# A change to a kernel

A Trainium2 kernel in raw Bass. Each change is traced through the code before it is run; then its result is given, and at the end why.

## The inputs

From the reference program:

~~~python
D_MODEL = 1024
BATCH = 1
SEQ = 256
DEPTH = 1
CTX_LEN = 256
GRID_W = 64
EPS = 1e-6
ATT_HEADS = 8
ATT_KV_HEADS = 2
ATT_GROUP = ATT_HEADS // ATT_KV_HEADS
HEAD_DIM = 128
ROPE_PAIRS_PER_AXIS = HEAD_DIM // 4
ROPE_THETA = 10000.0
Q_BLOCK = 128
GLA_HEADS = 4
GLA_DK = 64
GLA_DV = 128
GLA_RANK = 16
GLA_TAU = 16.0
GLA_CHUNK = 64
HY_WIDTH = 512
HY_ORDER = 2
HY_BANDS = 16
HY_EMB = 1 + 2 * HY_BANDS
HY_FFN = 64
HY_DECAY_SLOW = -math.log(1e-2) / 1.5
HY_DECAY_FAST = -math.log(1e-2) / 0.3
N_EXPERTS = 16
N_GROUPS = 4
EXPERTS_PER_GROUP = N_EXPERTS // N_GROUPS
TOP_K = 2
D_EXPERT = 512
N_BRANCH = 3
ATT_Q_W = ATT_HEADS * HEAD_DIM
ATT_KV_W = ATT_KV_HEADS * HEAD_DIM
GLA_K_W = GLA_HEADS * GLA_DK
GLA_V_W = GLA_HEADS * GLA_DV
KV_SPLITS = (ATT_KV_W, ATT_KV_W, GLA_K_W, GLA_V_W, 2 * GLA_RANK)
REST_SPLITS = (ATT_Q_W, GLA_K_W, GLA_V_W, 3 * HY_WIDTH, N_BRANCH * D_MODEL)
N_KV_COLS = sum(KV_SPLITS)
N_IN = N_KV_COLS + sum(REST_SPLITS)
DEPTH_2 = 2
PLE_DIM = 256
def setup_inputs(seed=0):
    out = dict(first_inputs(seed))
    for name, value in second_inputs(seed + 1).items():
        if name != "x":
            out[name + "_2"] = value
    return out
def setup_inputs(seed=0):
    import zlib
    import numpy as np
    out = dict(_drawn_inputs(seed))
    spreads = {}
    factors = {'q_norm_g': 8.0,
     'k_norm_g': 8.0,
     'gla_ba': 8.0,
     'gla_norm_g': 5.134,
     'hy_conv_b': 4.454,
     'hy_pos_b1': 8.0,
     'hy_sin_freq': 8.0,
     'hy_pos_b2': 5.719,
     'hy_decay': 2.85,
     'ab_q_norm_2': 8.0,
     'ab_kv_norm_2': 8.0,
     'c_subln_2': 8.0,
     'ffn_conv_b_2': 8.0}
    for name, (base, spread) in spreads.items():
        noise = np.random.default_rng([zlib.crc32(name.encode()), seed]).standard_normal(out[name].shape)
        drawn = base * np.exp(spread * noise) if base else spread * noise
        out[name] = jnp.asarray(drawn.astype(out[name].dtype))
    for name, factor in factors.items():
        out[name] = (out[name] * factor).astype(out[name].dtype)
    return out
~~~

## The kernel

This version passes the check below. Parts that the changes do not touch are left out, as marked.

~~~python
from collections import namedtuple
from contextlib import ExitStack
import math
import numpy as np
import concourse.bass as bass
from concourse import mybir
F32 = mybir.dt.float32
I32 = mybir.dt.int32
F32R = mybir.dt.float32r
ALU = mybir.AluOpType
ACT = mybir.ActivationFunctionType
AX = mybir.AxisListType
# ... lines 13 to 16 left out
EPS = 1e-6
# ... lines 18 to 20 left out
RAW = 5
RAW_FIRST = 3
WS = 3
AHEAD = 2
PIECE = 2048
# ... lines 26 to 32 left out
Q = (4, 5, 6, 7)
S = (2, 3)
FFN_BLOCKS = [(0, 512), (512, 512), (1024, 512), (1536, 512), (2048, 512), (2560, 256)]
# ... lines 36 to 83 left out
    at, n = {}, 0
    for k in small:
        at[k] = (n, out[k].shape[1])
# ... lines 87 to 130 left out
class Book:
    def __init__(self, sem):
        self.sem = sem
        self.value, self.level, self.banks, self.used = {}, {}, {}, {}
# ... lines 135 to 138 left out
    def at(self, *label):
        if not self.final and label not in self.value:
            return self.of(label[0]), 0, 0
        return self.of(label[0]), self.value[label], self.level[label]
    def bank(self, *label):
        return self.banks.get(label, 0)
# ... lines 145 to 158 left out
    def landed(self, i):
        s, n, _ = self.place(i)
        return self.sem(f"raw{s}"), 16 * n
# ... lines 162 to 165 left out
    def before(self, i):
# ... lines 167 to 172 left out
    def up(self, *label, by=1):
        b, s = self.book, SHARED.get(label[0], label[0])
        b.count[s] = b.count.get(s, 0) + by
        b.value[label], b.level[label] = b.count[s], self.pieces()
        return b.of(label[0]), by
    def wait_ge(self, sem, value, level=0):
        self.ahead(level)
        if value > self.seen.get(id(sem), 0):
            self.seen[id(sem)] = value
            self.eng.wait_ge(sem, value)
# ... lines 183 to 187 left out
class Memory:
    def __init__(self, nc, ctx, D, out):
        self.D, self.out = D, out
        def sb(name, cols, dt=F32):
            return ctx.enter_context(nc.sbuf_tensor(name, [128, cols], dt))
        self.raw = [sb(f"raw{i}", PIECE) for i in range(RAW - 1)]
        spare = nc.sbuf_base
        self.raw.append(sb(f"raw{RAW - 1}", PIECE))
# ... lines 196 to 200 left out
        self.mod = sb("mod", 96)[:, :].rearrange("p (m c) -> p m c", c=2)
# ... lines 202 to 204 left out
        at = nc.sbuf_base
        self.arena = sb("arena", ARENA)
        self.pairs = nc.alloc_sbuf_tensor_at("pairs", [128, ARENA], F32R, offset=at)
        self.bank = [ctx.enter_context(nc.psum_tensor(f"bank{i}", [128, 512], F32)) for i in range(8)]
# ... lines 209 to 221 left out
    def cols(self, name, n):
        if name not in self.stat_at:
            o = sum(k for _, k in self.stat_at.values())
            assert o + n <= 640
            self.stat_at[name] = (o, n)
        o, n = self.stat_at[name]
        return self.stat[:, o:o + n]
    def C(self, name):
        o, n = CAT[name]
        return self.cst[:, o:o + n]
    def vcol(self, name, i=0, n=1):
        return self.vec[:, VOFF[name] + i:VOFF[name] + i + n]
    def lay_out(self):
        f, pair = self.f, self.pair
        self.YHY = f(0, 1024, 4)
        self.HL = pair(1024, 8, "HL")
# ... lines 238 to 252 left out
        self.AB = [self.raw[RAW_FIRST + o][:, :].rearrange("p (i d n) -> p i d n", i=2, d=2) for o in range(2)]
        self.XN, self.FX = f(15392, 2048, 2), self.raw[RAW_FIRST][:, :].rearrange("p (i n) -> p i n", i=8)
# ... lines 255 to 258 left out
        self.TP = f(23584, 512)
        self.T1a = f(7712, 2048, 8)
        self.YATT = self.T1a
        self.HR = pair(9760, 8, "HR")
        self.KTa, self.VVa, self.QTa = f(13856, 1024, 2), f(14880, 1024, 4), f(15904, 2048, 8)
        self.RQa = [f(17952, 512), f(7712, 512)]
# ... lines 265 to 270 stand in the diff
        self.KE = f(9760, 2048).rearrange("p (i d f) -> p i d f", i=4, d=2)
        self.SS = f(11808, 2048).rearrange("p (d j c v) -> p d j c v", d=2, j=2, c=4)
        self.GKT, self.GKK, self.GV = f(13856, 1024, 2), f(14880, 1024, 4), f(15904, 2048, 4)
        self.GA, self.GQ, self.LA = f(17952, 512), f(18464, 512, 2), f(18976, 2048, 4)
        self.AT = [f(18976, 512), f(19488, 512)]
        self.RQg, self.RRg = f(20000, 512), f(20512, 512)
# ... lines 277 to 280 left out
        self.MT = self.raw[RAW_FIRST][:, :].rearrange("p (i n) -> p i n", i=8)
        self.BGh = self.raw[RAW - 1][:, 0:1024].rearrange("p (i n) -> p i n", i=4)
# ... lines 283 to 309 left out
        self.P = self.pairs[:, 20424:21192].rearrange("p (i n) -> p i n", i=2)
# ... lines 311 to 313 left out
        self.IDX = self.cols("idx", 4).bitcast(I32)
# ... lines 315 to 345 left out
def named(op, name, per=2):
    return Op(op.hi, op.lo, lambda k: ("lo", name, k // per))
def tokens_of(X, i):
    return Op(X.hi[:, :, i * 128:i * 128 + 128], X.lo[:, :, i * 128:i * 128 + 128], X.ready)
def tensor_program(K, M, pe):
    P = Program(K, pe)
    at, up, C, D, bank = K.at, P.up, M.C, M.D, M.bank
    turn, held, taken, late, ahead = {}, {}, [0], [], [AHEAD]
    P.pieces = lambda: taken[0] + ahead[0]
    def mm(o, l, r, start, stop):
        return pe.matmul(o, l, r, start=start, stop=stop, skip_group_check=True)
    def mm3(o, l, r, start, stop):
        mm(o, l[0], r[0], start, False)
        mm(o, l[0], r[1], False, False)
        return mm(o, l[1], r[0], False, stop)
    def chain(o, sides):
        for i, (l, r) in enumerate(sides):
            last = mm(o, l, r, i == 0, i == len(sides) - 1)
# ... lines 364 to 366 left out
    def claim(label, free, among=Q):
        turn[among] = turn.get(among, 0) + 1
        b = among[turn[among] % len(among)]
        if b in held:
            P.wait_ge(*at(*held[b]))
        held[b], K.banks[label] = free, b
        return bank[b]
    def take(src, k0, nk, c0, n, raw=False, place=None):
        i = taken[0]
        taken[0] += 1
        if not K.final and i == len(K.stream):
            K.stream.append(Piece(src, k0, nk, c0, n, raw, place))
        if raw:
            P.wait_ge(*K.landed(i))
            return Held(M.raw[K.place(i)[0]][:, 0:nk * n].rearrange("p (k n) -> p k n", k=nk), None, i)
        P.wait_ge(*at("lo_w", i))
        both = M.cut[K.slot(i)]
# ... lines 384 to 386 left out
        K.used[h.n] = label or ("used", h.n)
        inst.then_inc(*up(*K.used[h.n]))
    def group(name, m0, src, c0, nt, Xs, nk, free, width=128, banks=Q, hook=None):
        units = [(j, X) for j in range(nt) for X in Xs]
        n = nt * width
        per = min(PIECE // n, nk)
        outs = []
        for k0 in range(0, nk, per):
            kk = min(per, nk - k0)
            h = take(src, k0, kk, c0, n)
            for i in range((len(units) + 1) // 2):
                m = m0 + 2 * i // len(Xs)
                if k0 == 0:
                    outs.append(claim(("pj", name, m), free(m), banks))
                for u, (j, X) in enumerate(units[2 * i:2 * i + 2]):
                    c = slice(j * width, j * width + width)
                    for k in range(kk):
                        P.wait_ge(*at(*X.ready(k0 + k)))
                        last = mm3(outs[i][0:width, u * 256:u * 256 + 256], (h.hi[:, k, c], h.lo[:, k, c]),
                                   (X.hi[:, k0 + k, :], X.lo[:, k0 + k, :]), k0 + k == 0 and u == 0, k0 + k == nk - 1)
                if k0 + kk == nk and 2 * i + 2 < len(units):
                    last.then_inc(*up("pj", name, m))
            if k0 + kk == nk:
                leave(h, last, "pj", name, m)
            else:
                leave(h, last)
            if hook:
                hook()
    def project(name, src, c0, tiles, Xs, nk, free, width=128, banks=Q, hook=None):
# ... lines 416 to 425 stand in the diff
                for k in range(kp):
                    P.wait_ge(*at(*X.ready(k0 + k)))
                    last = mm3(outs[i // per][:, (i % per) * n:(i % per) * n + n],
                               (X.hi[:, k0 + k, :], X.lo[:, k0 + k, :]), (h.hi[:, k, :], h.lo[:, k, :]),
# ... lines 430 to 439 stand in the diff
            P.wait_ge(*K.load("cst"))
            P.wait_ge(*at("mrow", c))
            if c >= 4:
                P.wait_ge(*at("mod", 0))
            for m in range(4):
                o = 512 * (c % 2) + 128 * m
                last = mm(bank[0][:, 2 * (4 * c + m):2 * (4 * c + m) + 2], M.mrow[0:4, o:o + 128], C("fold")[0:4, :],
                          True, True)
            last.then_inc(*up("modcol", c))
    def mod_chunk(c):
        for k0 in (0, 4):
            h = take(D["w_mod"], k0, 4, 512 * c, 512)
            if k0 == 0:
                o = claim(("modrow", c), ("mrow", c), (1,))
            P.wait_ge(*at("sct"))
            for k in range(4):
                for i, x in enumerate((h.hi, h.lo)):
                    last = mm(o[:, :], M.sct[:, 4 * (k0 + k):4 * (k0 + k) + 128], x[:, k, :],
                              k0 + k == 0 and i == 0, k0 + k == 7 and i == 1)
            if k0:
                leave(h, last, "modrow", c)
            else:
                leave(h, last)
        mod_columns()
        if c not in (4, 5, 10, 11):
            late.append(c)
    def turn_block(key, src, among=Q, parts=1, name=None):
        outs = [claim(("tr", key, j), ("lo", name, j) if name else ("mo", key, j), among) for j in range(4)]
        for i in range(2) if parts == 1 else (0,):
            for j in range(4):
                for b in (i,) if parts == 1 else (0, 1):
                    P.wait_ge(*(at("xn", key, b) if parts == 1 else at("xn", key, b, j // 2)))
                    for t in range(2):
                        m, x = 2 * j + t, t * 256 + b * 128
                        last = turned(outs[j][:, x:x + 128], src[:, b, m * 128:m * 128 + 128])
                if i == 1 or parts == 2:
                    last.then_inc(*up("tr", key, j))
    def rows(key, w, X, nk, r0, tile, ready, first, last_, free, among, order, place=None, label=None):
        def tiles(h, k0, i, q):
            if first and k0 == 0:
                claim(("rw", key, i, q), free(i, q), (among[2 * i + q],))
            for k in range(2):
# ... lines 482 to 484 left out
                last = mm3(bank[among[2 * i + q]][:, :], (X.hi[:, x, t], X.lo[:, x, t]), (h.hi[:, k, c], h.lo[:, k, c]),
# ... lines 486 to 506 left out
    def spread_row(c, among):
        o = claim(("gr", c), ("G", c), among)
# ... lines 509 to 511 left out
        mm(o[:, :], C("fold")[0:5, 0:1].broadcast_to([5, 128]), M.mrow[0:5, x:x + 512], True, True).then_inc(*up("gr", c))
    def norm_sums(key, rq, m, among=S):
        o = claim(("nss", key), ("nn", key), among)
        P.wait_ge(*at("nsq", key))
        for i in range(m):
            last = mm(o[:, i:i + 1], rq[:, 128 * i:128 * i + 128], C("ones")[:, 0:1], True, True)
        last.then_inc(*up("nss", key))
    def norm_spread(key, rr, n):
        P.wait_ge(*at("nro", key))
        P.wait_ge(*at("nrr", key))
        mm(bank[K.bank("nss", key)][:, 0:n], C("ones"), rr, True, True).then_inc(*up("nbc", key))
    def rotate(key, ready, R, src, parts, among=S):
        o = claim(("rot", key), ("rs", key), among)
        P.wait_ge(*at(*ready))
        n = src.shape[1]
        mm(o[0:parts, 0:n], R, src, True, True).then_inc(*up("rot", key))
# ... lines 528 to 531 left out
    mm(o[0:64, 0:256], M.w1[0:33, :], M.pemb[0:33, :], True, True).then_inc(*up("ang", 0))
# ... lines 533 to 535 left out
    mm(o[0:64, 0:256], M.w2[0:64, :], M.hid[0:64, :], True, True).then_inc(*up("ang", 1))
    for o_ in range(2):
        for i in range(2):
            for q in (2 * o_, 2 * o_ + 1):
# ... lines 540 to 542 left out
                mm(o[:, :], M.hid[0:64, i * 128:i * 128 + 128], M.w3[0:64, q * 512:q * 512 + 512], True,
                   True).then_inc(*up("f", i, q))
    def filter_spectrum(o_):
        for j, (c0, s) in enumerate(((0, 0), (128, 0), (256, 1), (384, 1), (640, 0))):
            o = claim(("hf", o_, j), ("HFa" if j < 2 else "HF", o_, j), (2, 3, 4, 5, 6, 7))
            P.wait_ge(*K.load("dft"))
            P.wait_ge(*at("PM", o_))
            chain(o[:, :], [(M.DFf[:, i, c0:c0 + 128], M.PM[o_][:, s, i, :]) for i in range(2)]).then_inc(*up("hf", o_, j))
    def filter_sums(o_):
        o = claim(("hsm", o_), ("hsum", o_), (2, 3, 4, 5, 6, 7))
        P.wait_ge(*at("AB", o_))
        for c in range(4):
            last = chain(o[:, c:c + 1], [(M.AB[o_][:, i, d, 128 * c:128 * c + 128], C("ones")[:, 0:1])
                                         for i in range(2) for d in range(2)])
        last.then_inc(*up("hsm", o_))
    filter_spectrum(0)
    filter_sums(0)
    mod_chunk(0)
    filter_spectrum(1)
    mod_chunk(1)
    mod_chunk(2)
    turn_block("x", M.XN)
    ahead[0] = AHEAD
    mod_chunk(3)
    mod_columns()
# ... lines 568 to 582 stand in the diff
            chain(o[:, :], [(M.DFf[:, i, c0:c0 + 128], M.ZT[:, i, :]) for i in range(2)]).then_inc(*up("xf", o_, j))
    def convolved(o_, c0):
        o = claim(("yb", o_, c0), ("z", o_, c0 + 1))
        P.wait_ge(*K.load("dfti"))
        P.wait_ge(*at("YF", o_, 1))
        for c in (c0, c0 + 1):
# ... lines 589 to 629 stand in the diff
        P.wait_ge(*at("roped", ("ak", h // 4)))
        P.wait_ge(*at("KTa", h // 4))
        P.wait_ge(*at("roped", ("aq", h // 2 * 2)))
        mm(o[:, :], M.QTa[:, h, i * 128:i * 128 + 128], M.KTa[:, h // 4, :], True, True).then_inc(*up("s", "a", u))
    def flip(name, u, E, order):
        o = claim(("pt", name, u), ("PT", name, u), (6 + u % 2,))
        P.wait_ge(*at("en", name, u))
        for j, x in enumerate(order):
            last = turned(o[:, j * 128:j * 128 + 128], E[:, x * 128:x * 128 + 128])
        last.then_inc(*up("pt", name, u))
    def weighed(u):
        h = u // 2
        o = claim(("y", "a", u), ("YA", "a", u), (2 + u % 2,))
        P.wait_ge(*at("VVa", 2))
        P.wait_ge(*at("PT", "a", u))
        c0 = (h // 4) * 128
        chain(o[:, 0:128], [(M.VVa[:, j, c0:c0 + 128], M.PTa[u % 2][:, j * 128:j * 128 + 128])
                            for j in range(4)]).then_inc(*up("y", "a", u))
    for i in range(16 + 3):
        if i < 16:
            scores(i)
        if 2 <= i < 16 + 2:
# ... lines 652 to 657 stand in the diff
    for i in range(4):
        o = claim(("la", i), ("LAm", i))
        P.wait_ge(*at("GA", 0))
        P.wait_ge(*K.load("w2z", 2))
        chain(o[:, :], [(M.GA[96:128, i * 128:i * 128 + 128], M.W2[96:128, :]),
                        (C("ones")[96:97, :], M.W2B[96:97, :])]).then_inc(*up("la", i))
    for i0 in (0, 2):
# ... lines 665 to 671 left out
    project("gq", W, 2336, 2, (HL,), 8, lambda m: ("GQ",))
    for d, name in enumerate(("Tf", "Tb")):
        o = claim(("cum", d), ("EN", d))
        P.wait_ge(*at("LA", 3))
        for j in range(2):
            for i in range(2):
                x, f = j * 256 + i * 128, d * 256 + j * 128
                last = mm(o[:, x:x + 128], M.LA[:, i, f:f + 128], C(name), True, True)
        last.then_inc(*up("cum", d))
    for i in range(4):
        o = claim(("ke", i), ("KEe", i))
        for d in range(2):
            sides = [(C(("SG" if i < 2 else "SF") + "fb"[d]), M.LA[:, i, d * 256:d * 256 + 256])]
            if (i, d) == (2, 0):
                sides.append((C("ones"), M.LA[:, 3, 0:256]))
            if (i, d) == (3, 1):
                sides.append((C("ones"), M.LA[:, 2, 256:512]))
# ... lines 689 to 699 left out
    for n in range(3):
        for d in range(2):
# ... lines 702 to 704 left out
            for j in range(2):
                last = mm(o[:, j * 256:j * 256 + 256], M.KE[r, c // 2, d, j * 128:j * 128 + 128],
                          M.GV[r, c // 2, j * 256:j * 256 + 256], True, True)
            last.then_inc(*up("ss", d, n + 1))
    project("og", W, 2592, 4, (HL,), 8, lambda m: ("OG", m))
    def in_chunks(h):
# ... lines 711 to 714 left out
        for d in range(2):
            for i in range(2):
                x, t = (d * 2 + i) * 128, slice(i * 128, i * 128 + 128)
                last = mm(o[:, x:x + 128], M.EN[p, d, j, t], M.EP[p, d, j, t], True, True)
        last.then_inc(*up("gs", h))
    def gla_out(h):
# ... lines 721 to 723 left out
        if hh == 0:
            claim(("go", j), ("rn", "g", j), (2 + j,))
# ... lines 726 to 728 left out
        for i in range(2):
            for d in range(2):
                mm(o[:, x0 + i * 128:x0 + i * 128 + 128], M.GV[:, i, h * 128:h * 128 + 128], am[:, d, i, :],
# ... lines 732 to 734 left out
        for d in range(2):
            for c in range(4):
                last = mm(o[:, x0 + c * 64:x0 + c * 64 + 64], M.SS[p, d, j, c, :], M.EP[p, d, j, c * 64:c * 64 + 64],
# ... lines 738 to 751 left out
    def branch_gates(t0, steps):
        group("bg", t0, W, 4640 + 128 * t0, 4, (HL,), 8, lambda m: ("BG", m), banks=(6, 7) if t0 < 8 else Q,
              hook=lambda: steps.pop(0)())
# ... lines 755 to 776 left out
    def route():
# ... lines 778 to 782 left out
        last.then_inc(*up("rt"))
    def counts():
# ... lines 785 to 788 left out
        mm(o[:, 8:16], C("SFb"), hot, True, True).then_inc(*up("cnt"))
# ... lines 790 to 849 left out
    def slot_down(u):
        s, e = u // 4, u % 4
        X = M.HDS[u % 2]
# ... lines 853 to 876 left out
    def hidden(e, hook=lambda: None):
# ... lines 878 to 956 left out
    def ffn(i, X):
        wg, wu, wd = (D[n][i] for n in ("ffn_w_gate", "ffn_w_up", "ffn_w_down"))
        def hid(c):
            c0, n = FFN_BLOCKS[c]
            for w, x in ((wg, 0), (wu, 1)):
                per = PIECE // n
# ... lines 963 to 1002 left out
    W = D["ab_w_in"]
    X = named(M.XS, "XS0")
    group("bq", 0, W, 0, 4, (X,), 8, lambda m: ("rn", "bq", m))
    group("bk", 0, W, 512, 4, (X,), 8, lambda m: ("rn", "bk", m),
          hook=(lambda hooks: lambda: hooks.pop(0)())([lambda: turn_group("bq", 0, C("Ra"), M.RNb), lambda: None]))
    token_major("bv", W, 1024, 512, [tokens_of(X, i) for i in range(2)], 8, lambda i: ("VV", "b", i))
    turn_group("bk", 0, C("Ra"), M.RNb)
    for i in range(8 + 3):
        if i < 8:
            p = slice(64 * (i % 2), 64 * (i % 2) + 64)
            P.wait_ge(*at("roped", ("bq", i // 4 * 2)))
            P.wait_ge(*at("roped", ("bk", i // 4 * 2)))
# ... lines 1015 to 1024 left out
        last = mm3(o[0:96, 0:256], (h.hi[:, k, 160:256], h.lo[:, k, 160:256]), (X.hi[:, k, :], X.lo[:, k, :]), k == 0, k == 7)
    leave(h, last, "kr")
    def plain_sums(name, nk):
        o = claim(("ps", name), ("rmsq", name), Q)
        P.wait_ge(*at("sq", name, 0))
        chain(o[:, 0:NT], [(C("ones"), M.CSQ[:, k, :]) for k in range(nk)]).then_inc(*up("ps", name))
# ... lines 1031 to 1062 left out
    for i in range(8 + 3):
        if i < 8:
            P.wait_ge(*at("roped", ("lq", i // 2 * 2)))
# ... lines 1066 to 1075 left out
    W = D["c_w_qkv"]
    X = named(M.XC2, "XC2")
    order = [("cq", 0, 0), ("cq", 4, 512), ("ck", 0, 1024), ("ck", 4, 1536)]
    for n, (name, m0, c0) in enumerate(order):
        hooks = [lambda: None, lambda: None]
        if n:
            before, b0, _ = order[n - 1]
            hooks[0] = lambda before=before, b0=b0: turn_group(before, b0, C("Ra"), M.RNc)
        group(name, m0, W, c0, 4, (X,), 8, lambda m: ("rn", name, m), hook=lambda: hooks.pop(0)())
    blocks = [tokens_of(X, i) for i in range(2)]
# ... lines 1086 to 1098 left out
    for i in range(8 + 5):
        if i < 8:
            P.wait_ge(*at("roped", ("cq", i // 2 * 2)))
            P.wait_ge(*at("roped", ("ck", i // 2 * 2)))
# ... lines 1103 to 1113 left out
def vector_program(K, M, v):
    P = Program(K, v)
    at, up, C, D, w = K.at, P.up, M.C, M.D, P.wait_ge
# ... lines 1117 to 1127 left out
    P.ahead, P.pieces = cut_until, lambda: n_cut[0]
# ... lines 1129 to 1181 left out
    def over_root(key, X, XN, i):
        rs = M.cols(("rs", key), 2)[:, i:i + 1]
# ... lines 1184 to 1191 left out
    TAPS, SKIP = M.cols("taps", 8), M.cols("skip", 8)
    def filter_sums(o):
# ... lines 1194 to 1196 left out
        v.tensor_scalar(TAPS[:, c], M.bank[K.bank("hsm", o)][:, 0:4], EPS, None, ALU.add).then_inc(*up("hsum", o))
        w(*at("hsum", o))
        v.tensor_tensor(SKIP[:, c], TAPS[:, c], M.vcol("hy_skip", 4 * o, 4), ALU.mult).then_inc(*up("v"))
# ... lines 1200 to 1211 left out
    v.tensor_tensor(M.mod[:, 0:16, :], M.bank[0][:, 0:32].rearrange("p (m c) -> p m c", c=2),
                    long(M.vcol("b_mod", 0, 16), 2), ALU.add).then_inc(*up("mod", 0))
    def factors(key, scale, scl, gname):
        v.scalar_tensor_tensor(out=scl, in0=scale, scalar=1.0, in1=M.vcol(gname, 0, 8), op0=ALU.add,
                               op1=ALU.mult).then_inc(*up("scl", key))
    def second_parts(name, F, dst):
        for j in range(4):
            cut_lo(name, j, dst.lo[:, 2 * j:2 * j + 2, :], F[:, 2 * j:2 * j + 2, :], dst.hi[:, 2 * j:2 * j + 2, :])
    filter_sums(1)
    w(*at("mod", 0))
    factors("x", M.mod[:, 8:16, 0], M.cols("scl0", 8), "norm1_g")
    factors("c", M.mod[:, 8:16, 1], M.cols("scl1", 8), "norm1_g")
    second_parts("HL", M.FX, M.HL)
    def conv(m, src, dst, wname, w0, w1, *label):
        v.scalar_tensor_tensor(out=dst[:, 1:256], in0=src[:, 0:255], scalar=M.vcol(wname, w0), in1=dst[:, 1:256],
                               op0=ALU.mult, op1=ALU.add).then_inc(*up("v"))
# ... lines 1228 to 1234 stand in the diff
            for j in range(2):
                m = 4 * c + m0 + j
                conv(m, src[:, j * 256:j * 256 + 256], M.UV[:, m, :], "hy_conv_w", m, 24 + m, "uv", m)
    def products(o):
        for j in range(2):
            R, I = M.XF[:, j, :], M.XF[:, 2 + j, :]
            hf = lambda k: M.HF[:, 512 * (5 * o + k):512 * (5 * o + k) + 512]
# ... lines 1242 to 1245 left out
            if o:
                w(*at("yb", 0, 2))
# ... lines 1248 to 1257 left out
    def gated(o, dst):
        z = M.UV[:, 8:12, :]
        for c0 in (0, 2):
            w(*at("yb", o, c0))
            for c in (c0, c0 + 1):
                src = M.bank[K.bank("yb", o, c0)][:, (c - c0) * 256:(c - c0) * 256 + 256]
                v.scalar_tensor_tensor(out=z[:, c, :], in0=z[:, c, :], scalar=SKIP[:, 4 * o + c:4 * o + c + 1], in1=src,
                                       op0=ALU.mult, op1=ALU.add).then_inc(*up("v"))
# ... lines 1266 to 1278 stand in the diff
        v.reciprocal(rt, rt).then_inc(*up("v"))
        w(*at("v"))
        m = rt.shape[1]
        v.tensor_tensor(rr.rearrange("p (m t) -> p m t", m=m), wide(C("ident"), m), long(rt, 128),
                        ALU.mult).then_inc(*up("nrr", key))
    def normed(key, x, gcol):
        w(*at("nbc", key))
        n = x.shape[1]
        v.scalar_tensor_tensor(out=x, in0=x, scalar=gcol, in1=M.bank[K.bank("nss", key)][:, 0:n], op0=ALU.mult,
                               op1=ALU.mult).then_inc(*up("nn", key))
        w(*at("nn", key))
    def turn_cos(src, dst, cos, n):
        v.tensor_tensor(dst, src.rearrange("p (n t) -> p n t", n=n), wide(cos, n), ALU.mult).then_inc(*up("v"))
    def turn_sin(key, dst, sin, RC, n, lo, hi):
        w(*at("rot", key))
        c3 = RC[lo:hi, 0:n * 256].rearrange("p (n t) -> p n t", n=n)
        src = M.bank[K.bank("rot", key)][lo:hi, 0:n * 256]
        v.tensor_tensor(c3, src.rearrange("p (n t) -> p n t", n=n), wide(sin, n), ALU.mult).then_inc(*up("rs", key))
        w(*at("rs", key))
        v.tensor_tensor(dst, dst, c3, ALU.add).then_inc(*up("roped", key))
    def exponents(name, u, src, g, scale):
        mx, nm = M.cols((name, u, "mx"), g), M.cols((name, u, "nm"), g)
        v.tensor_reduce(mx, src.rearrange("p (g n) -> p g n", g=g), AX.X, ALU.max).then_inc(*up("v"))
        w(*at("v"))
        v.tensor_scalar(nm, mx, -scale, None, ALU.mult).then_inc(*up("nm", name, u))
    def divided(name, u, E, g):
        l = M.cols((name, u, "l"), g)
        n = 512 // g
        v.reciprocal(l, l).then_inc(*up("v"))
        w(*at("v"))
        for i in range(g):
# ... lines 1310 to 1333 stand in the diff
            exponents("a", i, M.bank[K.bank("s", "a", i)][:, :], 1, 128 ** -0.5)
# ... lines 1335 to 1340 stand in the diff
        w(*at("LAm", i))
        w(*at("LAl", i))
        v.tensor_tensor(M.LA[:, i, :], M.LA[:, i, :], M.LW[i % 2], ALU.subtract).then_inc(*up("LA", i))
    for i in range(4):
        w(*at("KEe", i))
        w(*at("GKK", 2))
        v.tensor_tensor(M.KE[:, i, :, :], M.KE[:, i, :, :], wide(M.GKK[:, i, :], 2), ALU.mult).then_inc(*up("KE", i))
    DC = M.cols("decay", 16).rearrange("p (d j c) -> p d j c", d=2, j=2)
# ... lines 1349 to 1359 left out
    for d in range(2):
        c0 = 0 if d == 0 else 3
        w(*at("ss", d, 0))
        b4 = M.bank[K.bank("ss", d, 0)][:, :].rearrange("p (j h v) -> p j h v", j=2, h=2)
        for h in range(2):
            v.tensor_copy(M.SS[64 * h:64 * h + 64, d, :, c0, :],
# ... lines 1366 to 1388 left out
    def gla_normed(j):
        x = M.YGLA[:, 2 * j:2 * j + 2, :]
        normed(("g", j), x.rearrange("p a t -> p (a t)"), M.vcol("gla_norm_g"))
        w(*at("OG", 2))
        v.tensor_tensor(x, x, M.OG[:, 2 * j:2 * j + 2, :], ALU.mult).then_inc(*up("YGLA", j))
    def long_branch(t0):
        for m in (t0, t0 + 2):
            w(*at("BG", m))
            w(*at("pj", "hy", m))
            src = M.bank[K.bank("pj", "hy", m)][:, :].rearrange("p (j t) -> p j t", j=2)
# ... lines 1399 to 1405 left out
    norm_spread(("g", 0), roots[0], M.RRg)
    long_branch(0)
    gla_normed(0)
    norm_spread(("g", 1), roots[1], M.RRg)
# ... lines 1410 to 1429 left out
    v.tensor_tensor(M.mod[:, 24:40, :], M.bank[0][:, 48:80].rearrange("p (m c) -> p m c", c=2),
                    long(M.vcol("b_mod", 24, 16), 2), ALU.add).then_inc(*up("mod", 1))
# ... lines 1432 to 1574 left out
        src = M.bank[2 + u % 2][:, :].rearrange("p (j t) -> p j t", j=4)
# ... lines 1576 to 1610 left out
    def small_operands():
# ... lines 1612 to 1619 left out
        v.tensor_scalar(SLN, M.vcol("c_subln_2"), 1.0 - LAMBDA_INIT, None, ALU.mult).then_inc(*up("v"))
# ... lines 1621 to 1653 left out
        for m0 in range(first, n_groups, 4):
# ... lines 1655 to 1675 left out
    def counted(u):
# ... lines 1677 to 1680 left out
        v.tensor_reduce(M.cols(("b", u, "l"), 2), E.rearrange("p (g n) -> p g n", g=2), AX.X, ALU.add).then_inc(*up("v"))
# ... lines 1682 to 1725 left out
        key = ("ln", i, which)
# ... lines 1727 to 1777 left out
    def activate_ffn(i, c):
        c0, n = FFN_BLOCKS[c]
# ... lines 1780 to 1853 left out
def scalar_program(K, M, a):
    P = Program(K, a)
    at, up, C, D, w = K.at, P.up, M.C, M.D, P.wait_ge
    n_cut = [0]
    def cut_until(level):
        while n_cut[0] < min(level, len(K.stream)):
# ... lines 1860 to 1862 left out
            if not p.raw:
# ... lines 1864 to 1867 left out
                a.activation(M.cut[K.slot(i)][:, 0:n], M.raw[K.place(i)[0]][:, 0:n], ACT.Copy).then_inc(*up("hi_w", i))
    P.ahead, P.pieces = cut_until, lambda: n_cut[0]
    def cut_hi(name, j, hi, src):
        a.activation(hi, src, ACT.Copy).then_inc(*up("hi", name, j))
    def root(key, sums, d, eps, dst):
        a.activation(dst, sums, ACT.Sqrt, scale=1.0 / d,
                     bias=C("eps")[:, EPSILONS.index(eps):EPSILONS.index(eps) + 1]).then_inc(*up("rmsq", key))
# ... lines 1875 to 1885 left out
    def mod_row(c, *before):
        w(*at("modrow", c))
        if before:
            w(*at(*(before if len(before) > 1 else ("modcol", before[0]))))
        a.activation(M.mrow[0:4, 512 * (c % 2):512 * (c % 2) + 512], M.bank[1][0:4, :], ACT.Copy).then_inc(*up("mrow", c))
# ... lines 1891 to 1902 left out
    for i in range(2):
        a.activation(M.dec[:, i, :], M.dcy, ACT.Exp, scale=C("negt")[:, i:i + 1]).then_inc(*up("dec", i))
# ... lines 1905 to 1918 left out
    def roots_of(key, X, i, junk):
        ss, rs = M.cols(("ss", key), 2), M.cols(("rs", key), 2)
        a.activation(junk, X[:, i, :], ACT.Square, accum_out=ss[:, i:i + 1]).then_inc(*up("ssq", key, i))
        w(*at("ssq", key, i))
        a.activation(rs[:, i:i + 1], ss[:, i:i + 1], ACT.Sqrt, scale=1.0 / 1024,
                     bias=C("eps")[:, 0:1]).then_inc(*up("std", key, i))
# ... lines 1925 to 1929 left out
    mod_row(0)
# ... lines 1931 to 1933 left out
    mod_row(1)
    cut_until(7)
    mod_row(2, 0)
    cut_until(8)
    mod_row(3, 1)
    def modulated(key, F, scl, shift, dst, name):
        w(*at("scl", key))
        for j in range(4):
            w(*at("tr", key, j))
            for t in range(2):
                k = 2 * j + t
                a.activation(F[:, k, :], M.bank[K.bank("tr", key, j)][:, t * 256:t * 256 + 256], ACT.Identity,
                             scale=scl[:, k:k + 1], bias=shift[:, k:k + 1]).then_inc(*(up("mo", key, j) if t else up("a")))
            w(*at("mo", key, j))
            cut_hi(name, j, dst.hi[:, 2 * j:2 * j + 2, :], F[:, 2 * j:2 * j + 2, :])
    modulated("x", M.FX, M.cols("scl0", 8), M.mod[:, 0:8, 0], M.HL, "HL")
# ... lines 1950 to 1966 stand in the diff
            w(*at("lo", "HL", 3))
# ... lines 1968 to 2017 stand in the diff
        w(*at("nm", name, u))
        for i in range(g):
            x = slice(i * n, i * n + n)
            label = up("ex", name, u) if i == g - 1 else up("a")
            if full:
                a.activation(E[:, x], src[:, x], ACT.Exp, bias=nm[:, i:i + 1], scale=scale,
                             accum_out=l[:, i:i + 1]).then_inc(*label)
            else:
                a.activation(E[:, x], src[:, x], ACT.Exp, bias=nm[:, i:i + 1], scale=scale).then_inc(*label)
# ... lines 2027 to 2043 left out
    for m in range(2):
        w(*at("pj", "gk", m))
        a.activation(M.GKT[:, m, :], M.bank[K.bank("pj", "gk", m)][:, :], ACT.Copy).then_inc(*up("GKT", m))
    w(*at("pj", "ga", 0))
    a.activation(M.GA[96:128, :], M.bank[K.bank("pj", "ga", 0)][96:128, :], ACT.Copy).then_inc(*up("GA", 0))
    for i in range(4):
        w(*at("pj", "gv", i))
        a.activation(M.GV[:, i, :], M.bank[K.bank("pj", "gv", i)][:, :], ACT.Copy).then_inc(*up("GV", i))
    for i in range(4):
# ... lines 2053 to 2058 left out
        a.activation(lw, lw, ACT.Exp, scale=-1.0).then_inc(*up("a"))
# ... lines 2060 to 2065 left out
    w(*at("pj", "gq", 0))
    a.activation(M.GQ, M.bank[K.bank("pj", "gq", 0)][:, :].rearrange("p (j t) -> p j t", j=2), ACT.Copy).then_inc(*up("GQ"))
    w(*at("LA", 3))
    for d in range(2):
        src = M.bank[K.bank("cum", d)][:, :].rearrange("p (j t) -> p j t", j=2)
        w(*at("cum", d))
        a.activation(M.EP[:, d, :, :], src, ACT.Exp, scale=1 / 16).then_inc(*up("a"))
        a.activation(M.EN[:, d, :, :], src, ACT.Exp, scale=-1 / 16).then_inc(*up("EN", d))
    for i in range(4):
        w(*at("ke", i))
        a.activation(M.KE[:, i, :, :], M.bank[K.bank("ke", i)][:, :].rearrange("p (d f) -> p d f", d=2), ACT.Exp,
                     scale=1 / 16).then_inc(*up("KEe", i))
    for m in (0, 2):
        w(*at("pj", "og", m))
        a.activation(M.OG[:, m:m + 2, :], M.bank[K.bank("pj", "og", m)][:, :].rearrange("p (j t) -> p j t", j=2),
# ... lines 2081 to 2083 left out
    def gla_root(j):
        w(*at("go", 2 * j + 1))
        norm_copy("g", j, M.YGLA[:, 2 * j:2 * j + 2, :].rearrange("p a t -> p (a t)"), M.RQg, K.bank("go", j))
        norm_root(("g", j), roots[j], EPS)
    def branch_gate(m, dst):
        w(*at("pj", "bg", m))
        a.activation(dst, M.bank[K.bank("pj", "bg", m)][:, :].rearrange("p (j t) -> p j t", j=2),
# ... lines 2091 to 2125 left out
    a.activation(M.S3, M.bank[K.bank("rt")][:, 0:32].rearrange("p (i e) -> p i e", i=2), ACT.Sigmoid).then_inc(*up("S3"))
# ... lines 2127 to 2206 left out
    def copied(name, m, dst, before=None, rows=128):
# ... lines 2208 to 2210 left out
        a.activation(dst[0:rows, :], M.bank[K.bank("pj", name, m)][0:rows, :], ACT.Copy).then_inc(*up("rn", name, m))
    def values(name, tag, dst):
        for i in range(2):
            w(*at("pj", name, i))
            a.activation(dst(i), M.bank[K.bank("pj", name, i)][:, :], ACT.Copy).then_inc(*up("VV", tag, i))
# ... lines 2216 to 2232 left out
    for m0 in (0, 2, 4):
# ... lines 2234 to 2243 left out
    for key, x, nk, d, dst in (("lq", M.CQ, 3, 384, ("CQS", M.CQS)), ("lk", M.CK, 2, 256, ("CKS", M.CKS))):
# ... lines 2245 to 2280 left out
    def layer_norm(i, which, dst):
        key = ("ln", i, which)
        MV, rs = M.cols("bn_aggr", 4), M.cols(("rs", "ln"), 2)
        def root(b):
            w(*at("var", key, b))
            a.activation(rs[:, b:b + 1], MV[:, 2 * b + 1:2 * b + 2], ACT.Sqrt,
                         bias=C("eps")[:, 1:2]).then_inc(*up("std", key, b))
# ... lines 2288 to 2297 left out
    def activate_ffn(i, c):
        c0, n = FFN_BLOCKS[c]
        tiles = [c0 // 128 + 2 * q for q in range(n // 256)]
        for m in tiles:
# ... lines 2302 to 2306 left out
            for j in range(2):
                a.activation(M.A0[:, par, j * 256:j * 256 + 256], M.bank[bg][:, j * 256:j * 256 + 256], ACT.Identity,
                             scale=M.vcol("ffn_conv_w_2", 66 * i + 22 + m + j),
                             bias=M.vcol("ffn_conv_b_2", 22 * i + m + j)).then_inc(*up("fc", i, m + j))
# ... lines 2311 to 2356 left out
def sync_program(K, M, sp):
    P = Program(K, sp)
    at, up, D, w = K.at, P.up, M.D, P.wait_ge
# ... lines 2360 to 2363 left out
    for i, p in enumerate(K.stream):
# ... lines 2365 to 2372 left out
        s, _, before = K.place(i)
# ... lines 2374 to 2380 left out
        sp.dma_start(M.raw[s][:, 0:p.nk * p.n].rearrange("p (k n) -> p k n", k=p.nk),
                     src).then_inc(*up(f"raw{s}", by=16))
# ... lines 2383 to 2388 left out
def gpsimd_program(K, M, g):
    P = Program(K, g)
    at, up, D, w = K.at, P.up, M.D, P.wait_ge
# ... lines 2392 to 2406 left out
    for n, (i, which) in enumerate(((0, 0), (0, 1), (1, 0), (1, 1))):
        if n:
            j, before = divmod(n - 1, 2)
# ... lines 2410 to 2422 left out
        M = Memory(nc, ctx, D, out)
        K = Book(sem)
# ... lines 2425 to 2429 left out
        K.count, K.final = {}, True
# ... lines 2431 to 2446 left out
def arrays(x):
# ... lines 2448 to 2454 left out
    blocks = lambda v: v.reshape(2, 128, 1024).transpose(1, 0, 2)
# ... lines 2456 to 2486 left out
~~~

## The check

Each version is built for the chip and then run in the instruction-level simulator with its race detector on. The run must end, and the outputs must be finite and agree with the reference within bounds. A version can fail by a data race, a semaphore race, a deadlock, NaN or inf, wrong values, a read of memory that it has not written, or a refusal by the build. The simulator fills memory that was never written with NaN and refuses most reads of bytes that still belong to an earlier tile.

## Change 1, to the kernel above

~~~diff
--- before.py
+++ after.py
@@ -265,6 +265,8 @@
         self.RRa = [f(18464, 512), f(8224, 512)]
         self.RNa = [f(18976, 512), f(8736, 512)]
         self.RCa = [f(19488, 512), f(9248, 512)]
+        self.QR = self.raw[RAW_FIRST][:, :].rearrange("p (i n) -> p i n", i=8)
+        self.RQq, self.RRq = ([self.raw[RAW - 1][:, o + 512 * i:o + 512 * i + 512] for i in range(2)] for o in (0, 1024))
         self.Ea = [f(20000 + 512 * i, 512) for i in range(3)]
         self.PTa = [f(21536 + 512 * i, 512) for i in range(2)]
         self.YGLA, self.OG = f(5664, 1024, 4), f(6688, 1024, 4)
@@ -416,10 +418,10 @@
         per = 4 // len(Xs) if width == 128 else tiles
         for t0 in range(0, tiles, per):
             group(name, t0, src, c0 + t0 * width, min(per, tiles - t0), Xs, nk, free, width, banks, hook)
-    def token_major(name, src, c0, n, blocks, nk, free):
+    def token_major(name, src, c0, n, blocks, nk, free, banks=Q, hook=None):
         per = 512 // n
         kp = min(PIECE // n, nk)
-        outs = [claim(("pj", name, i), free(i)) for i in range(0, len(blocks), per)]
+        outs = [claim(("pj", name, i), free(i), banks) for i in range(0, len(blocks), per)]
         for k0 in range(0, nk, kp):
             h = take(src, k0, kp, c0, n)
             for i, X in enumerate(blocks):
@@ -430,10 +432,14 @@
                                k0 + k == 0 and i % per == 0, k0 + k == nk - 1)
                 if k0 + kp == nk and i % per == per - 1 and i + 1 < len(blocks):
                     last.then_inc(*up("pj", name, i + 1 - per))
+                if hook and i + 1 < len(blocks):
+                    hook()
             if k0 + kp == nk:
                 leave(h, last, "pj", name, len(blocks) - per)
             else:
                 leave(h, last)
+            if hook:
+                hook()
     def mod_columns():
         while late:
             c = late.pop(0)
@@ -568,15 +574,18 @@
     filter_sums(1)
     W = D["w_in"]
     HL, HR = M.HL, M.HR
-    for c in (2, 0, 1):
-        project(("u", c), W, 3104 + 512 * c, 4, (HL,), 8, lambda m: ("uv", 4 * c + m + 1))
-    def spectrum(o_):
+    def input_columns(c, *hooks):
+        hooks = list(hooks)
+        group(("u", c), 0, W, 3104 + 512 * c, 4, (HL,), 8, lambda m: ("uv", 4 * c + m + 1),
+              hook=lambda: hooks.pop(0)())
+    def transposed(o_):
         for i in range(2):
             o = claim(("zt", o_, i), ("ZT", o_, i))
             P.wait_ge(*(at("z", 0, 3) if o_ else at("uv", 11)))
             for c in range(4):
                 last = turned(o[:, c * 128:c * 128 + 128], M.UV[:, 8 + c, i * 128:i * 128 + 128])
             last.then_inc(*up("zt", o_, i))
+    def spectrum(o_):
         for j, c0 in enumerate((0, 128, 512, 384)):
             o = claim(("xf", o_, j), ("XF", o_, j))
             P.wait_ge(*at("ZT", o_, 1))
@@ -589,41 +598,54 @@
             last = chain(o[:, (c - c0) * 256:(c - c0) * 256 + 256],
                          [(M.YF[:, j, c * 128:c * 128 + 128], M.DFi[:, j, :]) for j in range(4)])
         last.then_inc(*up("yb", o_, c0))
-    spectrum(0)
+    def queries(m0, *hooks):
+        hooks = list(hooks)
+        group("aq", m0, W, 1312 + m0 * 128, 4, (HL,), 8, lambda m: ("rn", "aq", m), hook=lambda: hooks.pop(0)())
+    def query_sums(m0, among):
+        keys = [("aq", m0 + 2 * i) for i in range(2)]
+        o = claim(("nss", keys[0]), ("nn", keys[1]), among)
+        K.banks[("nss", keys[1])] = K.banks[("nss", keys[0])]
+        for i, key in enumerate(keys):
+            P.wait_ge(*at("nsq", key))
+            for j in range(4):
+                last = mm(o[:, 4 * i + j:4 * i + j + 1], M.RQq[i][:, 128 * j:128 * j + 128], C("ones")[:, 0:1], True, True)
+            last.then_inc(*up("nss", key))
+    def query_spread(m):
+        before = ("aq", m - 2)
+        if m % 4:
+            P.wait_ge(*at("nn", before))
+        else:
+            P.wait_ge(*at("nro", ("aq", m + 2)))
+        norm_spread(("aq", m), M.RRq[m // 2 % 2], 512)
+    def query_turn(m, among):
+        rotate(("aq", m), ("nn", ("aq", m)), C("Rax"), M.QR[:, m:m + 2, :].rearrange("p a t -> p (a t)"), 128, among)
+    nothing = lambda: None
+    input_columns(2, nothing, nothing)
+    input_columns(0, lambda: transposed(0), lambda: spectrum(0))
+    input_columns(1, nothing, nothing)
     mod_chunk(6)
     convolved(0, 0)
     convolved(0, 2)
     mod_chunk(7)
+    transposed(1)
+    mod_chunk(8)
     spectrum(1)
-    mod_chunk(8)
+    queries(0, nothing, nothing)
     convolved(1, 0)
     convolved(1, 2)
     turn_block("c", M.XC)
-    mod_chunk(9)
+    queries(4, lambda: query_sums(0, (2,)), lambda: query_spread(0))
     P.wait_ge(*K.load("cst2"))
     tokens = [tokens_of(X, i) for X in (HL, HR) for i in range(2)]
     project("ak", W, 0, 2, (HL, HR), 8, lambda m: ("rn", "ak", m))
-    token_major("av", W, 256, 256, tokens, 8, lambda i: ("VVa", i))
-    for h in range(2):
-        norm_sums(("ak", h), M.RQa[h], 4)
-    for h in range(2):
-        norm_spread(("ak", h), M.RRa[h], 512)
-    for h in range(2):
-        rotate(("ak", h), ("nn", ("ak", h)), C("Rax"), M.RNa[h][:, 0:256], 128)
-    def q_group(m0, hooks):
-        group("aq", m0, W, 1312 + m0 * 128, 4, (HL,), 8, lambda m: ("rn", "aq", m), hook=lambda: hooks.pop(0)())
-    def q_sums(m0):
-        for i in range(2):
-            norm_sums(("aq", m0 + 2 * i), M.RQa[i], 4)
-    def q_spread(m0):
-        for i in range(2):
-            norm_spread(("aq", m0 + 2 * i), M.RRa[i], 512)
-        for i in range(2):
-            rotate(("aq", m0 + 2 * i), ("nn", ("aq", m0 + 2 * i)), C("Rax"), M.RNa[i], 128)
-    q_group(0, [lambda: None, lambda: None])
-    q_group(4, [lambda: q_sums(0), lambda: q_spread(0)])
-    q_sums(4)
-    q_spread(4)
+    query_spread(2)
+    mod_chunk(9)
+    query_turn(0, (3,))
+    steps = [lambda: [norm_sums(("ak", h), M.RQa[h], 4, (4 + h,)) for h in range(2)], lambda: query_turn(2, (2,)),
+             lambda: [norm_spread(("ak", h), M.RRa[h], 512) for h in range(2)],
+             lambda: [rotate(("ak", h), ("nn", ("ak", h)), C("Rax"), M.RNa[h][:, 0:256], 128) for h in range(2)]]
+    token_major("av", W, 256, 256, tokens, 8, lambda i: ("VVa", i), (6, 7), lambda: steps.pop(0)())
+    query_sums(4, (1,))
     def scores(u):
         h, i = u // 2, u % 2
         o = claim(("s", "a", u), ("ex", "a", u), (4 + u % 2,))
@@ -652,6 +674,10 @@
             flip("a", i - 2, M.Ea[(i - 2) % 3], (0, 1, 2, 3))
         if i >= 3:
             weighed(i - 3)
+        if i in (1, 3):
+            query_spread(3 + i)
+        elif i in (5, 6):
+            query_turn(4 + 2 * (i - 5), (1,))
     project("gk", W, 512, 2, (HL, HR), 8, lambda m: ("GKT", m))
     project("ga", W, 1184, 1, (HL, HR), 8, lambda m: ("GA", m))
     token_major("gv", W, 768, 512, tokens, 8, lambda i: ("GV", i))
@@ -1228,7 +1254,7 @@
         w(*at("v"))
         v.scalar_tensor_tensor(out=dst[:, 0:255], in0=src[:, 1:256], scalar=M.vcol(wname, w1), in1=dst[:, 0:255],
                                op0=ALU.mult, op1=ALU.add).then_inc(*up(*label))
-    for c in (2, 0, 1):
+    def input_columns(c):
         for m0 in (0, 2):
             src = M.bank[K.bank("pj", ("u", c), m0)]
             w(*at("uva", 4 * c + m0 + 1))
@@ -1266,13 +1292,15 @@
                 w(*at("v"))
                 v.scalar_tensor_tensor(out=dst[:, c, :], in0=z[:, c, :], scalar=TAPS[:, 4 * o + c:4 * o + c + 1],
                                        in1=M.UV[:, 4 * o + c, :], op0=ALU.mult, op1=ALU.mult).then_inc(*up("z", o, c))
+    input_columns(2)
+    input_columns(0)
     products(0)
     for i in range(2):
         over_root("c", M.XC, M.XC, i)
+    input_columns(1)
     gated(0, M.UV[:, 8:12, :])
     products(1)
     gated(1, M.YHY)
-    second_parts("HR", M.T1a, M.HR)
     w(*K.load("cst2"))
     def norm_spread(key, rt, rr):
         w(*at("nro", key))
@@ -1310,24 +1338,32 @@
             v.tensor_scalar(E[:, i * n:i * n + n], E[:, i * n:i * n + n], l[:, i:i + 1], None,
                             ALU.mult).then_inc(*(up("en", name, u) if i == g - 1 else up("v")))
     roots = [M.cols("root0", 4), M.cols("root1", 4)]
+    query_roots = [M.cols("root2", 4), M.cols("root3", 4)]
+    def query_spread(m):
+        norm_spread(("aq", m), query_roots[m // 2 % 2], M.RRq[m // 2 % 2])
+    def query_normed(m):
+        x = M.QR[:, m:m + 2, :].rearrange("p a t -> p (a t)")
+        normed(("aq", m), x, M.vcol("q_norm_g"))
+        turn_cos(x, M.QTa[:, m:m + 2, :], C("cosx"), 2)
+    def query_turned(m):
+        turn_sin(("aq", m), M.QTa[:, m:m + 2, :], C("sinx"), M.RCa[0], 2, 0, 128)
+    query_spread(0)
+    query_spread(2)
+    query_normed(0)
+    second_parts("HR", M.T1a, M.HR)
+    query_normed(2)
+    query_turned(0)
     for h in range(2):
         norm_spread(("ak", h), roots[h], M.RRa[h])
+    query_turned(2)
     for h in range(2):
         normed(("ak", h), M.RNa[h], M.vcol("k_norm_g"))
         v.tensor_copy(M.KTa[:, h, 256:512], M.RNa[h][:, 256:512]).then_inc(*up("KTa", h))
         turn_cos(M.RNa[h][:, 0:256], M.KTa[:, h:h + 1, 0:256], C("cosx"), 1)
     for h in range(2):
         turn_sin(("ak", h), M.KTa[:, h:h + 1, 0:256], C("sinx"), M.RCa[h], 1, 0, 128)
-    for m0 in (0, 4):
-        for i in range(2):
-            norm_spread(("aq", m0 + 2 * i), roots[i], M.RRa[i])
-        for i in range(2):
-            m = m0 + 2 * i
-            normed(("aq", m), M.RNa[i], M.vcol("q_norm_g"))
-            turn_cos(M.RNa[i], M.QTa[:, m:m + 2, :], C("cosx"), 2)
-        for i in range(2):
-            m = m0 + 2 * i
-            turn_sin(("aq", m), M.QTa[:, m:m + 2, :], C("sinx"), M.RCa[i], 2, 0, 128)
+    query_spread(4)
+    query_spread(6)
     for i in range(16 + 1):
         if i < 16:
             w(*at("s", "a", i))
@@ -1335,6 +1371,10 @@
         if i >= 1:
             w(*at("ex", "a", i - 1))
             divided("a", i - 1, M.Ea[(i - 1) % 3], 1)
+        if i in (1, 3):
+            query_normed(3 + i)
+        elif i in (5, 6):
+            query_turned(4 + 2 * (i - 5))
     for i in range(4):
         w(*at("LAe", i))
         v.tensor_scalar(M.LA[:, i, :], M.bank[K.bank("la", i)][:, :], 0.0, None, ALU.min).then_inc(*up("LAm", i))
@@ -1950,17 +1990,18 @@
     w(*K.load("vec"))
     w(*at("hf", 1, 4))
     w(*at("PM", 1))
-    for c in (2, 0, 1):
+    def input_columns(c):
         for m0 in (0, 2):
             w(*at("pj", ("u", c), m0))
             for j in range(2):
                 m = 4 * c + m0 + j
                 a.activation(M.UV[:, m, :], M.bank[K.bank("pj", ("u", c), m0)][:, j * 256:j * 256 + 256], ACT.Identity,
                              scale=M.vcol("hy_conv_w", 12 + m), bias=M.vcol("hy_conv_b", m)).then_inc(*up("uva", m))
-    def spectrum(o):
+    def transposed(o):
         for i in range(2):
             w(*at("zt", o, i))
             a.activation(M.ZT[:, i, :], M.bank[K.bank("zt", o, i)][:, :], ACT.Copy).then_inc(*up("ZT", o, i))
+    def spectrum(o):
         if o:
             w(*at("YF", 0, 1))
         else:
@@ -1968,50 +2009,57 @@
         for j in range(4):
             w(*at("xf", o, j))
             a.activation(M.XF[:, j, :], M.bank[K.bank("xf", o, j)][:, :], ACT.Copy).then_inc(*up("XF", o, j))
+    input_columns(2)
+    transposed(0)
+    input_columns(0)
     spectrum(0)
     w(*K.load("ctxT"))
     for i in range(2):
         roots_of("c", M.XC, i, M.raw[4][:, 1024 * i:1024 * i + 1024])
+    input_columns(1)
     mod_row(6, 2)
     mod_row(7, 3)
+    transposed(1)
+    mod_row(8, 6)
     spectrum(1)
-    mod_row(8, 6)
-    w(*at("yb", 1, 2))
-    modulated("c", M.T1a, M.cols("scl1", 8), M.mod[:, 0:8, 1], M.HR, "HR")
-    mod_row(9, 7)
     def norm_copy(name, m, x, rq, *free):
         key = (name, m)
         a.activation(x, M.bank[free[0]][:, 0:512], ACT.Copy).then_inc(*up("rn", name, m))
         w(*at("rn", name, m))
         a.activation(rq, x, ACT.Square).then_inc(*up("nsq", key))
-    def norm_root(key, rt, eps):
+    def norm_root(key, rt, eps, c=0):
         w(*at("nss", key))
         m = rt.shape[1]
-        a.activation(rt, M.bank[K.bank("nss", key)][:, 0:m], ACT.Sqrt, scale=1.0 / 128,
+        a.activation(rt, M.bank[K.bank("nss", key)][:, c:c + m], ACT.Sqrt, scale=1.0 / 128,
                      bias=C("eps")[:, EPSILONS.index(eps):EPSILONS.index(eps) + 1]).then_inc(*up("nro", key))
     roots = [M.cols("root0", 4), M.cols("root1", 4)]
+    query_roots = [M.cols("root2", 4), M.cols("root3", 4)]
+    def queries(m0):
+        for i in range(2):
+            m = m0 + 2 * i
+            w(*at("pj", "aq", m))
+            norm_copy("aq", m, M.QR[:, m:m + 2, :].rearrange("p a t -> p (a t)"), M.RQq[i], K.bank("pj", "aq", m))
+    def query_roots_of(m0):
+        w(*at("nss", ("aq", m0 + 2)))
+        for i in range(2):
+            norm_root(("aq", m0 + 2 * i), query_roots[i], EPS, 4 * i)
+    queries(0)
+    w(*at("yb", 1, 2))
+    modulated("c", M.T1a, M.cols("scl1", 8), M.mod[:, 0:8, 1], M.HR, "HR")
+    query_roots_of(0)
+    queries(4)
     w(*at("lo", "HR", 3))
     for h in range(2):
         w(*at("pj", "ak", h))
         norm_copy("ak", h, M.RNa[h], M.RQa[h], K.bank("pj", "ak", h))
+    mod_row(9, 7)
     for h in range(2):
         norm_root(("ak", h), roots[h], EPS)
     for i in (0, 2):
         w(*at("pj", "av", i))
         a.activation(M.VVa[:, i:i + 2, :], M.bank[K.bank("pj", "av", i)][:, :].rearrange("p (i n) -> p i n", i=2),
                      ACT.Copy).then_inc(*up("VVa", i))
-    for m0 in (0, 4):
-        for i in range(2):
-            m = m0 + 2 * i
-            w(*at("pj", "aq", m))
-            if m0:
-                w(*at("roped", ("aq", m - 4)))
-            else:
-                w(*at("roped", ("ak", i)))
-                w(*at("KTa", i))
-            norm_copy("aq", m, M.RNa[i], M.RQa[i], K.bank("pj", "aq", m))
-        for i in range(2):
-            norm_root(("aq", m0 + 2 * i), roots[i], EPS)
+    query_roots_of(4)
     def weights(name, u, src, E, g, scale, full=True):
         nm, l = M.cols((name, u, "nm"), g), M.cols((name, u, "l"), g)
         n = 512 // g
~~~

### Trace

1. Hunks in order.
   - Memory: `QR` on raw[3], `RQq` on raw[4] 0..1023, `RRq` on raw[4] 1024..2047.
   - `token_major`: `banks` and `hook`.
   - PE front: `input_columns`, `transposed` and `spectrum` split, `queries`, `query_sums`, `query_spread`, `query_turn`; mod chunks 8 and 9 move; `av` goes to banks 6,7 with four steps.
   - PE attention loop: spreads at i=1,3, turns at i=5,6 on bank 1.
   - Vector: input columns split, `HR` cut later, columns root2/root3, query pieces interleaved.
   - Scalar: same split, `norm_root` gains `c`, mod rows 8 and 9 move, the waits on `roped` and `KTa` before `norm_copy` go.

2. Shapes of the views. raw is [128, 2048]; `i=8` gives [128,8,256], so `QR[:, m:m+2, :]` is 512 columns. The generator yields two lists, at 0/512 and 1024/1536. All are fp32 SBUF operands for PE, Vector and Scalar, and outputs of 512 fp32 fill one bank. These are legal.

3. Who used raw[3] and raw[4] before? raw[3] held AB[0] and FX. Scalar reaches `queries(0)` after `w(*at("lo", "HL", 3))` in spectrum(0), the last read of FX. raw[4] held AB[1], read by PE in filter_sums(1) before every u group, and the junk of `roots_of`, which Scalar itself waits for through `ssq`. Vector writes RRq after over_root for c, hence after both squares. Whether streamed pieces use slots 3 and 4 this early is decided in `place`, which is left out; the piece count is unchanged, and FX, MT and BGh already occupy those slots on either side of this span.

4. Hook counts. A group with n=512 has per=4 and nk=8, so two pieces and two hooks; every caller gives two. For `av`, n=256 and kp=8 give one piece and four blocks: hooks after blocks 0, 1, 2 and one after `leave`. `steps` has four entries. The pops match.

5. Does a hook inside a piece break cutting? At taken=T the level is T+2, so the last piece cut is T+1. With three slots it needs piece T-2 to have been left, which holds even while T-1 is open.

6. Does u0 with its hooks stall? Call the Q banks b0..b3. u2 takes b0,b1; u0 takes b2,b3; zt takes b0,b1, waiting for uv of c=2. Then xf0 takes b2, needing uv 1. Scalar runs columns(2), transposed(0), columns(0), spectrum(0), and Vector runs columns(2), columns(0), products(0). Both `pj` increments of u0 precede the second hook. This moves. Accumulating banks b2,b3 and zt banks b0,b1 differ during the first hook.

7. u1 and the gates. Vector's over_root c needs `std`, which Scalar gives before its columns(1). gated(0) reads UV[0:4] and UV[8:12], both written; gated(1) reads UV[4:8], written by columns(1) ahead of it. transposed(1) waits on `z`,0,3. ZT is rewritten after Scalar waited xf 0,3, and XF after YF 0,1. Whether the early ZT write overlaps another live buffer depends on left-out layout lines.

8. Mod rows. mod_row(8,6) needs modcol 6, issued at the end of mod_chunk(7). mod_row(9,7) needs modcol 7, at the end of mod_chunk(8). Chunk 9 claims bank 1 after mrow 8. Scalar reaches mod_row(9) after the `ak` copies, whose inputs PE issued before chunk 9. No cycle.

9. Shared sums bank. `query_sums(0,(2,))` puts aq0 in columns 0:4 and aq2 in 4:8 of bank 2. Each matmul starts its own result; clearing bits leaves data, and nothing accumulates there. Can the 512-wide spread of aq0 destroy aq2's sums? `P.wait_ge(*at("nro", ("aq", m + 2)))` makes PE wait until Scalar read 4:8. Can Scalar read while PE still writes? `w(*at("nss", ("aq", m0 + 2)))` waits for both, which is also what the PSUM page of the Trainium skill requires, since it guards by bank and quadrant. The spread of aq2 waits `nn` of aq0, Vector's last read. `K.banks` is set for the second key, so Vector finds bank 2.

10. Reuse of RQq, RRq and roots. Scalar's queries(4) overwrites RQq after waiting nss aq2. Vector overwrites RRq[0], RRq[1] for aq4, aq6 after nbc of aq0, aq2. root2 is rewritten after nss aq6, which PE issues after waiting nrr aq2; Vector's reads are done.

11. Middle order. PE: queries(0), convolved, turn_block c, queries(4) with sums 0 and spread 0, ak, spread 2, chunk 9, turn 0, av. Scalar: queries(0), modulated c, query roots 0, queries(4), ak copies. Vector: spread 0, 2, normed 0, cut HR, normed 2, turned 0. nbc aq0 precedes ak, so HR is cut before ak needs it. normed 2 awaits spread 2, after ak. Each wait points backwards.

12. av steps. Step one claims banks 4 and 5 and needs nsq ak, already reachable on Scalar. Step two, turn aq2 on bank 2, waits nn aq2. Step three needs nro and nrr ak; Scalar gives nro after mod_row 9, Vector gives nrr before query_turned(2). Step four claims banks 2 and 3, needing rs aq0 and rs aq2; query_turned(2) precedes normed ak. Banks 6,7 stay with av. No stall.

13. Arena overlaps. QTa and RCa[0] are written earlier than before, but after nbc aq0 and rot aq0, which PE issues after turn_block c and convolved(1): older PE readers are finished. RQa[1], RNa[1] lie in T1a (7712..9759); Scalar waits `lo`,HR,3 first. YATT is the same range during attention, and the late queries use only raw[3], raw[4] and RCa[0] at 19488, outside it. The query turns and the turn of ak 0 share RCa[0]: between one add and the next write Vector waits for a later instruction of its own (on `v` in `norm_spread` of ak and in `exponents` in the attention loop, on `nn` in `normed` of ak), so the add is complete; its reads of results go through `rs`, so the stale read that the VectorE page describes does not arise.

14. Attention loop. query_sums(4,(1,)) waits mrow 9. PE i=1 spreads aq4 after nrr, written by Vector before its loop; Vector i=1 norms it. i=3 spreads aq6 after nn aq4. i=5 turns aq4 after nn aq6 (claim), i=6 turns aq6 after rs aq4. Vector does each in the same i. scores(8) needs roped aq4, scores(12) aq6: both are earlier. The transposed-weight copies do not appear in the Vector loop, so weighed(0) before spread aq6 does not depend on normed 6.

15. Removed Scalar waits on roped/KTa guarded RNa and RQa against query copies; those copies now go to QR and RQq, so nothing is left unguarded. cols grows by 8 towards the assert at 640; the total cannot be formed.

16. Weighing: no fault is found in printed lines. Open are the unseen load conditions of ctxT, the site of XC and ZT, and the cols total. The riskiest new access is the 512-wide spread over the shared sums bank, closed by the wait on `nro` of m+2. The forecast is a pass.

Verdict before the run: it passes the check (chance of passing: 83 in 100).

### Result

The version passed the check. It also gave the right result on a Trainium2 chip.

## Why change 1 passed

A near version failed with a data race:

~~~text
PsumBankConflict: PSUM bank conflict (core 0): Activation READ(bank2) and the earlier PE WRITE(bank2) both use PSUM bank 2, partitions 0-31, and nothing orders them: the earlier instruction is PE instruction #734 and engine Activation is only synchronized with PE instructions through #730.
Prior Instruction I-883 :  PE Matmult out=[dt.float32@bank2_set+7:[[512, 128], [1, 1]]] in=[dt.float32@cst_set+128:[[1945, 128], [1, 1]], dt.float32@raw4_set+896:[[2048, 128], [1, 128]]] start_tensor_calc=True stop_tensor_calc=True tile_size=(128, 128) tile_position=(0, 0)  update:S[s_nss]++1
[cut]
~~~

From that version to this one:

~~~diff
--- before.py
+++ after.py
@@ -2041,4 +2041,5 @@
             norm_copy("aq", m, M.QR[:, m:m + 2, :].rearrange("p a t -> p (a t)"), M.RQq[i], K.bank("pj", "aq", m))
     def query_roots_of(m0):
+        w(*at("nss", ("aq", m0 + 2)))
         for i in range(2):
             norm_root(("aq", m0 + 2 * i), query_roots[i], EPS, 4 * i)
~~~

The fragile place is the shared sums bank. `query_sums(0, (2,))` writes the four sums of ("aq", 0) to columns 0 to 3 of bank 2, raises `nss`, and then writes those of ("aq", 2) to columns 4 to 7. Scalar reads the first four through `norm_root(..., 4 * i)`. The line that keeps this right is `w(*at("nss", ("aq", m0 + 2)))` in `query_roots_of`: it holds Scalar until both sets are complete.

The near version lacked that line. Its first `norm_root` waited only for the `nss` of ("aq", 0). In the message Activation is synchronized with PE through #730, while #734 writes `bank2_set+7`, column 7, from `raw4_set+896`, which is `RQq[1]` at 512 + 384. That is the fourth and last sum of ("aq", 2), four instructions later. The columns differ, but the bank and the quadrant are the same. The deciding rule is on the PSUM page and in the message: two engines must be ordered by bank and quadrant, not by address.

The opposite danger, the 512-column spread of ("aq", 0) overwriting sums not yet read, is closed by `P.wait_ge(*at("nro", ("aq", m + 2)))`. The same two waits serve the second half on bank 1.

The trace in hindsight. The forecast was right. Step 9 decided it: it asked whether Scalar could read while PE still wrote, and closed that with the same wait the near version lacked. Step 16 ranked the 512-wide spread highest, another hazard of the same bank.
Step 13 is false at "the late queries use only raw[3], raw[4] and RCa[0]": they also write `QTa`, tiles 4 to 7, at 16928 to 17951, still outside `YATT`.
Steps 3, 7, 15 and 16 left piece placement, the load conditions of `ctxT`, the sites of `XC` and `ZT`, and the `cols` total to left-out lines. The simulator run settles these for the check, and the chip result was right as well.

To carry over. When two results with separate semaphore increments are packed into one PSUM bank and quadrant, check that the other engine's first read waits for the last write there, not only for its own columns, unless the later write itself waits for that read. Check too that a full-bank overwrite waits for every reader.
